# A change to a kernel

A Trainium2 kernel in Tile for eight cores. Each change is traced through the code before it is run; then its result is given, and at the end why.

## The inputs

From the reference program:

~~~python
D_MODEL = 1024
BATCH = 1
SEQ = 256
DEPTH = 2
N_A = DEPTH // 2
N_B = DEPTH - N_A
GLA_HEADS = 4
GLA_KD = D_MODEL // 2
GLA_VD = D_MODEL
GLA_DK = GLA_KD // GLA_HEADS
GLA_DV = GLA_VD // GLA_HEADS
GLA_RANK = 16
GLA_TAU = 16.0
GLA_CHUNK = 64
FOX_HEADS = 16
FOX_HEAD_DIM = 64
FOX_WIDTH = FOX_HEADS * FOX_HEAD_DIM
FOX_BLOCK = 128
D_FF = 2816
PLE_DIM = 256
LN_EPS = 1e-5
DEEPNORM_ALPHA = (2 * DEPTH) ** 0.25
DEEPNORM_BETA = (8 * DEPTH) ** -0.25
kernel_name = "yoco_gla_fox_macaron_deepnorm"
_drawn_inputs = setup_float32
def setup_float32(seed: int = 0) -> dict:
    key = jax.random.key(0)
    ks = jax.random.split(key, 32)
    f32 = jnp.float32
    def nrm(k, shape, fan_in, scale=1.0):
        return jax.random.normal(k, shape, f32) * (scale * fan_in ** -0.5)
    def gain(k, shape):
        return 1.0 + 0.02 * jax.random.normal(k, shape, f32)
    def bias(k, shape):
        return 0.02 * jax.random.normal(k, shape, f32)
    gla_in_width = 2 * GLA_KD + 2 * GLA_VD + GLA_RANK
    return {
        "x": jax.random.normal(ks[0], (BATCH, SEQ, D_MODEL), f32),
        "p": jax.random.normal(ks[1], (DEPTH, BATCH, SEQ, PLE_DIM), f32),
        "ffn1_w_in": nrm(ks[2], (DEPTH, D_MODEL, 2 * D_FF), D_MODEL),
        "ffn1_w_out": nrm(ks[3], (DEPTH, D_FF, D_MODEL), D_FF, DEEPNORM_BETA),
        "ln1_g": gain(ks[4], (DEPTH, D_MODEL)),
        "ln1_b": bias(ks[5], (DEPTH, D_MODEL)),
        "gla_w_in": nrm(ks[6], (N_A, D_MODEL, gla_in_width), D_MODEL),
        "gla_w_a2": nrm(ks[7], (N_A, GLA_RANK, GLA_KD), GLA_RANK),
        "gla_b_a": bias(ks[8], (N_A, GLA_KD)),
        "gla_gn_g": gain(ks[9], (N_A, GLA_VD)),
        "gla_gn_b": bias(ks[10], (N_A, GLA_VD)),
        "gla_w_o": nrm(ks[11], (N_A, GLA_VD, D_MODEL), GLA_VD, DEEPNORM_BETA),
        "fox_w_kvf": nrm(ks[12], (D_MODEL, 2 * FOX_WIDTH + FOX_HEADS), D_MODEL),
        "fox_b_f": 2.0 + 2.0 * jax.random.uniform(ks[13], (FOX_HEADS,), f32),
        "fox_w_in": nrm(ks[14], (N_B, D_MODEL, 2 * FOX_WIDTH), D_MODEL),
        "fox_w_o": nrm(ks[15], (N_B, FOX_WIDTH, D_MODEL), FOX_WIDTH, DEEPNORM_BETA),
        "ln2_g": gain(ks[16], (DEPTH, D_MODEL)),
        "ln2_b": bias(ks[17], (DEPTH, D_MODEL)),
        "ffn2_w_in": nrm(ks[18], (DEPTH, D_MODEL, 2 * D_FF), D_MODEL),
        "ffn2_w_out": nrm(ks[19], (DEPTH, D_FF, D_MODEL), D_FF, DEEPNORM_BETA),
        "ple_w_gate": nrm(ks[20], (DEPTH, D_MODEL, D_MODEL), D_MODEL),
        "ple_w_proj": nrm(ks[21], (DEPTH, PLE_DIM, D_MODEL), PLE_DIM, DEEPNORM_BETA),
        "ln3_g": gain(ks[22], (DEPTH, D_MODEL)),
        "ln3_b": bias(ks[23], (DEPTH, D_MODEL)),
    }
def setup_float32(seed=0):
    import zlib
    import numpy as np
    out = dict(_drawn_inputs(seed))
    spreads = {}
    factors = {'gla_w_a2': 2.913,
     'gla_b_a': 8.0,
     'gla_gn_g': 26.735,
     'gla_gn_b': 27.406,
     'fox_b_f': 30.576}
    for name, (base, spread) in spreads.items():
        noise = np.random.default_rng([zlib.crc32(name.encode()), seed]).standard_normal(out[name].shape)
        drawn = base * np.exp(spread * noise) if base else spread * noise
        out[name] = __import__('jax').numpy.asarray(drawn.astype(out[name].dtype))
    for name, factor in factors.items():
        out[name] = (out[name] * factor).astype(out[name].dtype)
    return out
def setup_inputs():
    return {k: jnp.asarray(v).astype(jnp.bfloat16) for k, v in setup_float32(0).items()}
~~~

## The kernel

This version passes the check below. Lines that stand in the diff are not repeated here, as marked.

~~~python
import heapq
from concourse import mybir
import concourse.bass as bass
from concourse.masks import make_identity, make_lower_triangular, make_upper_triangular
G = [list(range(8))]
AF = mybir.ActivationFunctionType
OP = mybir.AluOpType
BF = mybir.dt.bfloat16
F32 = mybir.dt.float32
I32 = mybir.dt.int32
CORES = ("core_a", "core_b", "hbm")
# ... lines 12 to 18 stand in the diff
        "ffn2_w_out": (None, CORES, None),
        "gla_w_o": (None, CORES, None),
        "fox_w_o": (None, CORES, None),
        "gla_gn_g": (None, CORES),
        "gla_gn_b": (None, CORES),
        "ple_w_gate": (None, None, CORES),
        "ple_w_proj": (None, None, CORES),
    }
class Kernel:
    def __init__(self, tc, ins, outs):
        self.tc, self.nc, self.ins, self.out = tc, tc.nc, ins, outs[0]
    def load(self, eng, out, in_):
        ins = eng.dma_start(out=out, in_=in_)
        lst = self.loads
        if eng is self.nc.sync and self.window and len(lst) >= self.window:
            self.tc.add_manual_dep(
                ins.ins, lst[-self.window].ins.name,
                mybir.DependencyInfo(mybir.DependencyClass.Sync, mybir.DependencyReason.DATA),
                reason="load window")
        if eng is self.nc.sync:
            lst.append(ins)
        return ins
    def load_ffn(self, name, l, w, wo):
        nc, ins = self.nc, self.ins
        src = ins[name + "_w_in"][l].rearrange("(p k) n -> p k n", p=128)
        for k in range(0, 8, 2):
            self.load(nc.sync, w[:, k:k + 2, 0, 0:352], src[:, k:k + 2, bass.ds(self.pS * 352, 352)])
            self.load(nc.sync, w[:, k:k + 2, 1, 0:352], src[:, k:k + 2, bass.ds(self.pS * 352 + 2816, 352)])
        so = ins[name + "_w_out"][l]
        for b in range(2):
            self.load(nc.sync, wo[:, b, :], so[b * 128:(b + 1) * 128, :])
        self.load(nc.sync, wo[0:96, 2, :], so[256:352, :])
    def build(self):
        tc, nc, ins = self.tc, self.nc, self.ins
        self.loads, self.window = [], 8
        with tc.sbuf_pool(name="const", bufs=1) as cp, tc.sbuf_pool(name="work", bufs=2) as wp, \
                tc.psum_pool(name="psum", bufs=1) as pp:
# ... lines 56 to 67 stand in the diff
            for i in range(3):
                for j, s in enumerate("gb"):
                    nc.scalar.dma_start(out=self.lnp[:, i, j, :, :], in_=ins[f"ln{i+1}_{s}"].rearrange("l (p k) -> p l k", p=128))
# ... lines 71 to 80 stand in the diff
            self.window = 4
            self.gq = T([128, 8, 128], BF, "gq")
            self.gk = T([128, 8, 128], BF, "gk")
            self.gr = T([128, 8, 128], BF, "gr")
            self.gv = T([128, 8, 256], BF, "gv")
            self.load(nc.sync, self.gr[:], gw[:, :, bass.ds(self.pS * 128 + 2048, 128)])
            self.load(nc.sync, self.gq[:], gw[:, :, bass.ds(hS * 128, 128)])
            self.load(nc.sync, self.gk[:], gw[:, :, bass.ds(hS * 128 + 512, 128)])
            for k in range(0, 8, 4):
                self.load(nc.sync, self.gv[:, k:k + 4], gw[:, k:k + 4, bass.ds(hS * 256 + 1024, 256)])
            self.gwo = T([128, 1024], BF, "gwo")
            self.load(nc.sync, self.gwo[:], ins["gla_w_o"][0])
            self.wgate = T([128, 2, 1024], BF, "wgate")
            self.wproj = T([128, 2, 256], BF, "wproj")
            self.p_sb = T([128, 2, 2, 256], BF, "p_sb")
            self.load(nc.sync, self.p_sb[:].rearrange("t l h n -> t (l h) n"), ins["p"].rearrange("l o (h t) n -> t (l o h) n", t=128))
            self.load(nc.sync, self.wproj[:], ins["ple_w_proj"].rearrange("l (p k) n -> p l (k n)", p=128))
            self.load(nc.sync, self.wgate[:, 0], ins["ple_w_gate"][0].rearrange("(p k) n -> p (k n)", p=128))
            self.load_ffn("ffn2", 0, self.ffw["20"], self.ffo["20"])
            fk = ins["fox_w_kvf"].rearrange("(p k) n -> p k n", p=128)
            fi = ins["fox_w_in"][0].rearrange("(p k) n -> p k n", p=128)
            self.fk = T([128, 8, 128], BF, "fk")
            self.fv = T([128, 8, 130], BF, "fv")
            self.fq = T([128, 8, 128], BF, "fq")
            self.fg = T([128, 8, 128], BF, "fg")
            self.fwo = T([128, 1024], BF, "fwo")
            self.bfr = T([128, 2], BF, "bfr")
            self.load(nc.sync, self.fv[:, :, 128:130], fk[:, :, bass.ds(self.pS * 2 + 2048, 2)])
            self.load(nc.sync, self.fv[:, :, 0:128], fk[:, :, bass.ds(self.pS * 128 + 1024, 128)])
            self.load(nc.sync, self.fk[:], fk[:, :, bass.ds(self.pS * 128, 128)])
            self.load(nc.sync, self.bfr[:], ins["fox_b_f"][bass.ds(self.pS * 2, 2)].unsqueeze(0).to_broadcast([128, 2]))
            self.load_ffn("ffn1", 1, self.ffw["11"], self.ffo["11"])
            self.load(nc.sync, self.fq[:], fi[:, :, bass.ds(self.pS * 128, 128)])
            self.load(nc.sync, self.fg[:], fi[:, :, bass.ds(self.pS * 128 + 1024, 128)])
            self.load(nc.sync, self.fwo[:], ins["fox_w_o"][0])
            self.load(nc.sync, self.wgate[:, 1], ins["ple_w_gate"][1].rearrange("(p k) n -> p (k n)", p=128))
# ... lines 117 to 122 stand in the diff
            identf = T([128, 128], F32, "identf")
            nc.vector.tensor_copy(identf[:], self.ident[:])
            hi = float(1.4140625)
# ... lines 126 to 131 stand in the diff
            nc.vector.tensor_tensor(self.selw[:], iv[:, 0:4, :], iv[:, 4:8, :], op=OP.add)
            nc.vector.tensor_tensor(self.selw[:, 0:2, :], self.selw[:, 0:2, :], self.selw[:, 2:4, :], op=OP.add)
# ... lines 134 to 139 stand in the diff
            nc.gpsimd.memset(self.tri[:], 1.0)
            nc.gpsimd.affine_select(out=self.tri[:, 0:128], in_=self.tri[:, 0:128], compare_op=OP.is_ge, fill=0.0,
                                    base=0, pattern=[[1, 128]], channel_multiplier=-1)
            self.neg = T([128, 128], BF, "neg")
            nc.gpsimd.memset(self.neg[:], 0.0)
            nc.gpsimd.affine_select(out=self.neg[:], in_=self.neg[:], compare_op=OP.is_ge, fill=NEG,
                                    base=0, pattern=[[-1, 128]], channel_multiplier=1)
            self.rmask = T([128, 128], F32, "rmask")
# ... lines 148 to 190 stand in the diff
        while q:
            t, i = heapq.heappop(q)
            try:
                dt = next(gens[i])
# ... lines 195 to 256 stand in the diff
        pT = self.sb([128, 2, 128], BF, "pT", h)
        tp = self.ps([128, 2, 128], BF, "ptp", "T")
# ... lines 259 to 265 stand in the diff
            nc.tensor.matmul(zp[:, 1, :], pT[:, kb, :], self.wproj[:, l, kb * 128:(kb + 1) * 128], start=(kb == 0), stop=(kb == 1))
        th = self.sb([128, 128], F32, "plth", h)
        nc.scalar.activation(th[:], zp[:, 0, :], AF.Tanh, scale=0.5)
        pl = self.sb([128, 128], BF, "pl", h)
        nc.vector.scalar_tensor_tensor(pl[:], th[:], 1.0, zp[:, 1, :], op0=OP.add, op1=OP.mult)
# ... lines 271 to 325 stand in the diff
        sem = cc.sems[(s * 2 + h) * 2 + 1]
        ev = self.ag[s][h]
        n = cc.remote_dma_broadcast_einops(ev[:], xn[:].rearrange("p t k -> p (t k)"), remote_sem=sem, repeat="R p f -> S p R f")
        cc.wait_inc(sem, n, acquire=[ev[:]])
# ... lines 330 to 515 stand in the diff
    Kernel(tc, ins, outs).build()
~~~

## The check

Each version is built for the chip and then run in the instruction-level simulator with its race detector on. The run must end, and the outputs must be finite and agree with the reference within bounds. A version can fail by a data race, a semaphore race, a deadlock, NaN or inf, wrong values, a read of memory that it has not written, or a refusal by the build. The simulator fills memory that was never written with NaN and refuses most reads of bytes that still belong to an earlier tile. Tile gives a tile its slot at its first write; tiles of one tag take their slots in the order in which the code first writes them, while other ready work may be reordered; a deadlock over slots is found when the kernel is built.

## Change 1, to the kernel above

~~~diff
--- before.py
+++ after.py
@@ -12,7 +12,8 @@
 ALPHA = 4.0 ** 0.25
 EPS = 1e-5
 NEG = -1.0e9
-MAN = False
+OFF = 5.5
+SETL, SETS = "natural_log_exp_and_others", "silu_and_others"
 def input_shard_spec():
     return {
         "ffn1_w_out": (None, CORES, None),
@@ -56,12 +57,12 @@
             self.cp, self.wp, self.pp = cp, wp, pp
             T = lambda shape, dt, name: cp.tile(shape, dt, name=name)
             self.pS = nc.sync.partition_id()
-            x_sb = [T([128, 1024], BF, f"x_sb{h}") for h in range(2)]
+            x_sb = [self.sb([128, 1024], BF, "part", h) for h in range(2)]
             for h in range(2):
                 nc.scalar.dma_start(out=x_sb[h][:], in_=ins["x"][0, h * 128:(h + 1) * 128, :])
             self.ffw, self.ffo = {}, {}
             for key in ("10", "20", "11", "21"):
-                self.ffw[key] = T([128, 8, 2, 384], BF, f"ffw{key}")
+                self.ffw[key] = T([128, 8, 2, 352], BF, f"ffw{key}")
                 self.ffo[key] = T([128, 3, 1024], BF, f"ffo{key}")
             self.load_ffn("ffn1", 0, self.ffw["10"], self.ffo["10"])
             self.lnp = T([128, 3, 2, 2, 8], BF, "lnp")
@@ -71,10 +72,11 @@
             gw = ins["gla_w_in"][0].rearrange("(p k) n -> p k n", p=128)
             self.wa = T([128, 8, 16], BF, "wa")
             self.load(nc.sync, self.wa[:], gw[:, :, 3072:3088])
-            self.wa2 = T([17, 128], BF, "wa2")
+            self.wa2 = T([16, 128], BF, "wa2")
+            self.ba = T([1, 128], BF, "ba")
             hS = self.pS // 2
             self.load(nc.sync, self.wa2[0:16, :], ins["gla_w_a2"][0][:, bass.ds(hS * 128, 128)])
-            self.load(nc.sync, self.wa2[16:17, :], ins["gla_b_a"][:, bass.ds(hS * 128, 128)])
+            self.load(nc.sync, self.ba[:], ins["gla_b_a"][:, bass.ds(hS * 128, 128)])
             self.gn = T([128, 2], BF, "gn")
             self.load(nc.sync, self.gn[:, 0:1], ins["gla_gn_g"].rearrange("o p -> p o"))
             self.load(nc.sync, self.gn[:, 1:2], ins["gla_gn_b"].rearrange("o p -> p o"))
@@ -117,6 +119,8 @@
             self.load_ffn("ffn2", 1, self.ffw["21"], self.ffo["21"])
             self.pV = nc.vector.partition_id()
             self.pT = nc.tensor.partition_id()
+            warm = T([128, 512], BF, "warm")
+            nc.vector.memset(warm[:], 0.0)
             self.ident = T([128, 128], BF, "ident")
             make_identity(nc, self.ident[:])
             self.ident2 = T([128, 3, 128], BF, "ident2")
@@ -126,6 +130,9 @@
             nc.vector.tensor_scalar(self.ident2[:, 0, :], identf[:], hi, None, op0=OP.mult)
             nc.vector.tensor_scalar(self.ident2[:, 1, :], identf[:], ALPHA - hi, None, op0=OP.mult)
             nc.vector.tensor_scalar(self.ident2[:, 2, :], identf[:], 0.5, None, op0=OP.mult)
+            self.own = T([128, 2, 128], BF, "own")
+            nc.vector.memset(self.own[:], 0.0)
+            nc.vector.tensor_copy(self.own[:, bass.ds(self.pV // 4, 1), :], self.ident2[:, 2:3, :])
             self.sel = T([128, 16], BF, "sel")
             self.selw = T([128, 4, 16], F32, "selw")
             iv = identf[:].rearrange("p (j t) -> p j t", t=16)
@@ -134,6 +141,10 @@
             nc.vector.tensor_tensor(self.sel[:], self.selw[:, 0, :], self.selw[:, 1, :], op=OP.add)
             self.ones = T([128, 128], BF, "ones")
             nc.vector.memset(self.ones[:], 1.0 / 1024.0)
+            self.one = T([1, 128], BF, "one")
+            nc.vector.memset(self.one[:], 1.0)
+            self.eps = T([128, 1], F32, "eps")
+            nc.vector.memset(self.eps[:], EPS)
             self.zeros = T([128, 64], BF, "zeros")
             nc.vector.memset(self.zeros[:], 0.0)
             self.tri = T([128, 256], BF, "tri")
@@ -148,43 +159,48 @@
             nc.gpsimd.memset(self.rmask[:], 1.0)
             nc.gpsimd.memset(self.rmask[:, 0:1], 0.0)
             nc.gpsimd.memset(self.rmask[:, 64:65], 0.0)
-            for key in ("10", "20", "11", "21"):
-                nc.gpsimd.memset(self.ffw[key][:, :, :, 352:384], 0.0)
+            self.jV = (self.pV % 2) * 128
+            self.lnf = T([128, 3, 2, 2, 8], F32, "lnf")
+            nc.vector.tensor_scalar(self.lnf[:, :, 0], self.lnp[:, :, 0], 0.375, None, op0=OP.mult)
+            nc.vector.tensor_copy(self.lnf[:, :, 1], self.lnp[:, :, 1])
             self.gnf = T([128, 2], F32, "gnf")
-            nc.gpsimd.tensor_copy(self.gnf[:], self.gn[:])
             self.bff = T([128, 2], F32, "bff")
-            nc.gpsimd.tensor_copy(self.bff[:], self.bfr[:])
-            self.jV = nc.vector.snap((self.pV % 2) * 128) if False else (self.pV % 2) * 128
-            self.lnf = T([128, 3, 2, 2, 8], F32, "lnf")
-            nc.gpsimd.tensor_copy(self.lnf[:], self.lnp[:])
             self.a2a = [[T([128, 1024], BF, f"a2a{s}_{h}") for h in range(2)] for s in range(6)]
             self.ag = [[T([128, 8, 128], BF, f"ag{s}_{h}") for h in range(2)] for s in range(6)]
             shared = [t[:] for s in range(6) for h in range(2) for t in (self.a2a[s][h], self.ag[s][h])]
             self.kT = T([128, 256], BF, "kT")
             self.vS = [T([128, 128], BF, f"vS{h}") for h in range(2)]
-            self.nl = [T([128, 2, 2], BF, f"nl{h}") for h in range(2)]
+            self.nl = T([128, 2, 2, 2], BF, "nl")
+            self.fl = T([128, 2, 2], F32, "fl")
             self.gstate = T([128, 256], BF, "gstate")
+            self.wz = T([128, 8, 128], BF, "wz")
+            self.stage = [0, 0]
+            E = mybir.EngineType
             with tc.collective(replica_groups=G, shared_outs=shared, sems=24) as cc:
                 self.cc = cc
-                self.x0 = []
-                self.xown = [None, None]
-                for h in range(2):
-                    x0 = T([128, 8, 128], BF, f"x0T{h}")
-                    for k4 in range(2):
-                        ps = pp.tile([128, 4, 128], BF, name="xtp", tag="gu", bufs=4)
-                        for k in range(4):
-                            nc.tensor.transpose(ps[:, k, :], x_sb[h][:, k4 * 4 + k::8], self.ident[:])
-                        if k4 == 0:
-                            nc.vector.tensor_copy(x0[:, 0:4, :], ps[:])
-                        else:
-                            nc.scalar.copy(x0[:, 4:8, :], ps[:])
-                    xo = T([128, 16, 8], BF, f"xown{h}")
-                    nc.vector.tensor_copy(xo[:].rearrange("p t k -> p k t"), x0[:, :, bass.ds(self.pV * 16, 16)])
-                    self.x0.append(x0)
-                    self.xown[h] = xo
-                self.xs = [(lambda k, h=h: self.x0[h][:, k, :]) for h in range(2)]
-                self.pTt = [[None, None], [None, None]]
-                self.merge([self.half(0), self.half(1)], [0.0, 0.01])
+                with tc.manual_schedule(engines={E.PE, E.Activation, E.DVE, E.Pool}):
+                    nc.scalar.preload_act_table_set(SETS)
+                    wps = self.ps([128, 512], F32, "warmp", "T")
+                    for i in range(7):
+                        nc.tensor.matmul(wps[:], warm[:, 0:128], warm[:], start=True, stop=True)
+                    self.x0 = []
+                    self.xown = [None, None]
+                    for h in range(2):
+                        x0 = T([128, 8, 128], BF, f"x0T{h}")
+                        for k4 in range(2):
+                            ps = self.ps([128, 4, 128], BF, "xtp", f"{'XZ'[k4]}{h}")
+                            for k in range(4):
+                                nc.tensor.transpose(ps[:, k, :], x_sb[h][:, k4 * 4 + k::8], self.ident[:])
+                            if k4 == 0:
+                                nc.vector.tensor_copy(x0[:, 0:4, :], ps[:])
+                            else:
+                                nc.scalar.copy(x0[:, 4:8, :], ps[:])
+                        xo = T([128, 16, 8], BF, f"xown{h}")
+                        nc.vector.tensor_copy(xo[:].rearrange("p t k -> p k t"), x0[:, :, bass.ds(self.pV * 16, 16)])
+                        self.x0.append(x0)
+                        self.xown[h] = xo
+                    self.xs = [(lambda k, h=h: self.x0[h][:, k, :]) for h in range(2)]
+                    self.merge([self.half(0), self.half(1), self.prep()], [0.0, OFF + 1.9, 6.0])
     def merge(self, gens, starts):
         q = [(s, i) for i, s in enumerate(starts)]
         heapq.heapify(q)
@@ -195,62 +211,101 @@
                 heapq.heappush(q, (t + dt, i))
             except StopIteration:
                 pass
+    def prep(self):
+        nc = self.nc
+        nc.gpsimd.tensor_copy(self.gnf[:], self.gn[:])
+        nc.gpsimd.tensor_copy(self.bff[:], self.bfr[:])
+        tp = self.ps([16, 8, 128], BF, "wtp", "T")
+        for k in range(8):
+            nc.tensor.transpose(tp[:, k, :], self.wa[:, k, :], self.ident[:])
+        waT = self.sb([16, 8, 128], BF, "waT", 0)
+        nc.vector.tensor_copy(waT[:], tp[:])
+        yield 0.8
+        for z in range(2):
+            wp = self.ps([128, 4, 128], F32, "wzp", "T")
+            for k in range(4):
+                nc.tensor.matmul(wp[:, k, :], waT[:, z * 4 + k, :], self.wa2[0:16, :], start=True, stop=True)
+            nc.scalar.copy(self.wz[:, z * 4:z * 4 + 4, :], wp[:])
+            yield 0.8
     def half(self, h):
-        yield from self.ffn(h, "10")
+        yield from self.ffn(h, "10", first=True)
+        if h == 1:
+            self.nc.scalar.preload_act_table_set(SETL)
         yield from self.reduce_ln(h, 0, 0, 0)
         yield from self.gla(h)
+        if h == 1:
+            self.nc.scalar.preload_act_table_set(SETS)
         yield from self.reduce_ln(h, 1, 1, 0)
         yield from self.ffn(h, "20", ple=0)
         yield from self.reduce_ln(h, 2, 2, 0)
-        yield from self.kvf(h)
-        yield from self.ffn(h, "11")
+        yield from self.ffn(h, "11", kvf=True)
         yield from self.reduce_ln(h, 3, 0, 1)
         yield from self.fox(h)
+        if h == 1:
+            self.nc.scalar.preload_act_table_set(SETS)
         yield from self.reduce_ln(h, 4, 1, 1)
         yield from self.ffn(h, "21", ple=1)
         yield from self.reduce_ln(h, 5, 2, 1)
         yield from self.store(h)
     def ps(self, shape, dt, name, tag):
-        bufs = {"gu": 4, "Y": 1, "S": 1, "T": 1}[tag]
-        return self.pp.tile(shape, dt, name=name, tag=tag, bufs=bufs)
+        return self.pp.tile(shape, dt, name=name, tag=tag, bufs=1)
     def sb(self, shape, dt, name, h):
         return self.wp.tile(shape, dt, name=name, tag=name + f"_{h}", bufs=1)
-    def ffn(self, h, key, ple=None):
+    def ffn(self, h, key, ple=None, first=False, kvf=False):
         nc = self.nc
         w, wo, xs = self.ffw[key], self.ffo[key], self.xs[h]
-        g = self.ps([128, 3, 128], F32, "ffg", "gu")
-        u = self.ps([128, 3, 128], F32, "ffu", "gu")
-        for k in range(8):
+        sil, hT = [None] * 3, [None] * 3
+        M = (128, 128, 96)
+        sil = [self.sb([128, 128], F32, f"sil{b}", h) for b in range(3)]
+        hT = [self.sb([128, 128], BF, f"hT{b}", h) for b in range(3)]
+        def up(ps, j, b, k, start, stop):
+            c = slice(b * 128, b * 128 + M[b])
+            nc.tensor.matmul(ps[0:M[b], j, :], w[:, k, 0, c], xs(k), start=start, stop=False)
+            nc.tensor.matmul(ps[0:M[b], j + 1, :], w[:, k, 1, c], xs(k), start=False, stop=stop)
+        def act(ps, j, b):
+            m = M[b]
+            nc.scalar.activation(sil[b][0:m], ps[0:m, j, :], AF.Silu)
+            nc.vector.scalar_tensor_tensor(hT[b][0:m], sil[b][0:m], 0.5, ps[0:m, j + 1, :], op0=OP.mult, op1=OP.mult)
+        if first and h == 0:
+            X = self.ps([128, 4, 128], F32, "ffx", f"X{h}")
+            Z = self.ps([128, 2, 128], F32, "ffz", f"Z{h}")
+            for k in range(8):
+                up(Z, 0, 1, k, k == 0, k == 7)
+                for b in ((0, 2) if k < 7 else (2, 0)):
+                    up(X, b, b, k, k + b == 0, k == 7 and b == 0)
+                if k % 2:
+                    yield 1.0
+            act(Z, 0, 1)
+            act(X, 0, 0)
+            yield 0.6
+            act(X, 2, 2)
+            order = (1, 0, 2)
+        else:
             for b in range(3):
-                nc.tensor.matmul(g[:, b, :], w[:, k, 0, b * 128:(b + 1) * 128], xs(k), start=(k + b == 0), stop=(k + b == 9))
-                nc.tensor.matmul(u[:, b, :], w[:, k, 1, b * 128:(b + 1) * 128], xs(k), start=(k + b == 0), stop=(k + b == 9))
-            if k == 3:
-                yield 1.3
-        sil = self.sb([128, 3, 128], F32, "sil", h)
-        nc.scalar.activation(sil[:], g[:], AF.Silu)
-        hT = self.sb([128, 3, 128], BF, "hT", h)
-        nc.vector.scalar_tensor_tensor(hT[:], sil[:], 0.5, u[:], op0=OP.mult, op1=OP.mult)
-        yield 1.3
+                ps = self.ps([128, 2, 128], F32, "ffx", f"{'XZX'[b]}{h}")
+                for k in range(8):
+                    up(ps, 0, b, k, k == 0, k == 7)
+                act(ps, 0, b)
+                yield 0.9
+            order = (0, 1, 2)
         if ple is not None:
             pl = self.ple(h, ple)
-        Y = self.ps([128, 1024], F32, "Y", "Y")
-        def mm(n, b):
-            K = 128 if b < 2 else 96
-            nc.tensor.matmul(Y[:, n * 512:(n + 1) * 512], hT[0:K, b, :], wo[0:K, b, n * 512:(n + 1) * 512],
-                             start=(b == 0), stop=(b == 2))
-        if ple is None:
+            yield 0.3
+        if kvf:
+            self.kvf_f(h)
+        Y = [self.ps([128, 512], F32, f"Y{n}", f"Y{n}") for n in range(2)]
+        for i, b in enumerate(order):
+            if i == 2 and ple is not None:
+                for n in range(2):
+                    nc.tensor.matmul(Y[n][:, bass.ds((self.pT % 4) * 128, 128)], self.own[:, n, :], pl[:], start=False, stop=False)
             for n in range(2):
-                for b in range(3):
-                    mm(n, b)
-        else:
-            for n in range(2):
-                mm(n, 0)
-                mm(n, 1)
-            nc.tensor.matmul(Y[:, bass.ds(self.pT * 128, 128)], self.ident2[:, 2, :], pl[:], start=False, stop=False)
-            mm(0, 2)
-            mm(1, 2)
-        self.evac_send(h, Y)
-        yield 3.5
+                nc.tensor.matmul(Y[n][:], hT[b][0:M[b]], wo[0:M[b], b, n * 512:(n + 1) * 512], start=(i == 0), stop=(i == 2))
+            yield 0.45
+        if kvf and h == 1:
+            nc.scalar.preload_act_table_set(SETL)
+        yield from self.evac_send(h, Y)
+        if kvf:
+            self.kvf(h)
     def ple(self, h, l):
         nc = self.nc
         xs = self.xs[h]
@@ -259,7 +314,7 @@
         for kb in range(2):
             nc.tensor.transpose(tp[:, kb, :], self.p_sb[:, l, h, kb::2], self.ident[:])
         nc.vector.tensor_copy(pT[:], tp[:])
-        zp = self.ps([128, 2, 128], F32, "zp", "gu")
+        zp = self.ps([128, 2, 128], F32, "zp", "T")
         for k in range(8):
             nc.tensor.matmul(zp[:, 0, :], xs(k), self.wgate[:, l, k * 128:(k + 1) * 128], start=(k == 0), stop=(k == 7))
         for kb in range(2):
@@ -271,55 +326,56 @@
         return pl
     def evac_send(self, h, Y):
         nc, cc = self.nc, self.cc
-        s = self.stage[h] if hasattr(self, "stage") else None
-        if not hasattr(self, "stage"):
-            self.stage = [0, 0]
-            s = 0
+        s = self.stage[h]
         part = self.sb([128, 1024], BF, f"part", h)
-        nc.vector.tensor_copy(part[:, 0:512], Y[:, 0:512])
-        nc.scalar.copy(part[:, 512:1024], Y[:, 512:1024])
+        nc.vector.tensor_copy(part[:, 0:512], Y[0][:])
+        nc.scalar.copy(part[:, 512:1024], Y[1][:])
         sem = cc.sems[(s * 2 + h) * 2]
         recv = self.a2a[s][h]
         n = cc.remote_dma_broadcast_einops(recv[:], part[:], remote_sem=sem, rearrange="R (S t) f -> S (R t) f")
         cc.wait_inc(sem, n, acquire=[recv[:]])
-    def rsqrt(self, v, n, name, h):
-        nc = self.nc
-        y = self.sb([128, n], F32, name + "y", h)
-        t = self.sb([128, n], F32, name + "t", h)
-        nc.vector.tensor_scalar(y[:].bitcast(I32), v.bitcast(I32), -0.5, 1597463007.0, op0=OP.mult, op1=OP.add)
-        for _ in range(3):
-            nc.vector.tensor_tensor(t[:], y[:], y[:], op=OP.mult)
-            nc.vector.scalar_tensor_tensor(t[:], t[:], -0.5, v, op0=OP.mult, op1=OP.mult)
-            nc.vector.scalar_tensor_tensor(y[:], t[:], 1.5, y[:], op0=OP.add, op1=OP.mult)
-        return y
+        yield 0.6
     def reduce_ln(self, h, s, i, l):
         nc, cc = self.nc, self.cc
         recv = self.a2a[s][h]
-        S = self.ps([128, 128], F32, "lnS", "S")
+        S = self.ps([128, 160], F32, "lnS", "S")
         xo = self.xown[h][:].rearrange("p t k -> p (t k)")
-        nc.tensor.matmul(S[:], self.ident2[:, 0, :], xo, start=True, stop=False)
-        nc.tensor.matmul(S[:], self.ident2[:, 1, :], xo, start=False, stop=False)
-        for k in range(8):
-            nc.tensor.matmul(S[:, k::8], recv[:, k::8], self.sel[:], start=False, stop=(k == 7))
+        nc.tensor.matmul(S[:, 0:128], self.ident2[:, 0, :], xo, start=True, stop=False)
+        nc.tensor.matmul(S[:, 0:128], self.ident2[:, 1, :], xo, start=False, stop=False)
+        yield 1.4
+        for k in range(8):
+            nc.tensor.matmul(S[:, k:128:8], recv[:, k::8], self.sel[:], start=False, stop=(k == 7))
+        yield 0.3
         rr = self.sb([128, 2, 128], BF, "rr", h)
-        nc.vector.tensor_copy(rr[:, 0, :], S[:])
-        nc.scalar.activation(rr[:, 1, :], S[:], AF.Square)
-        st = self.ps([128, 2, 16], F32, "lnst", "T")
-        for k in range(8):
-            nc.tensor.matmul(st[:], self.ones[:], rr[:, :, k::8], start=(k == 0), stop=(k == 7))
-        mv = self.sb([128, 2, 16], F32, "mv", h)
-        nc.vector.tensor_copy(mv[:], st[:])
-        v = self.sb([128, 16], F32, "lnv", h)
-        nc.vector.tensor_tensor(v[:], mv[:, 0, :], mv[:, 0, :], op=OP.mult)
-        nc.vector.tensor_tensor(v[:], mv[:, 1, :], v[:], op=OP.subtract)
-        nc.vector.tensor_scalar(v[:], v[:], 0.0, EPS, op0=OP.max, op1=OP.add)
-        y = self.rsqrt(v[:], 16, "lnr", h)
-        d = self.sb([128, 16, 8], F32, "lnd", h)
+        nc.vector.tensor_copy(rr[:, 0, :], S[:, 0:128])
+        nc.vector.tensor_tensor(rr[:, 1, :], S[:, 0:128], rr[:, 0, :], op=OP.mult)
+        yield 0.5
+        st = S[:, 128:160].rearrange("p (a t) -> p a t", a=2)
+        for k in range(8):
+            nc.tensor.matmul(st, self.ones[:], rr[:, :, k::8], start=(k == 0), stop=(k == 7))
+        yield 0.4
         bc = lambda a: a.unsqueeze(2).to_broadcast([128, 16, 8])
         bk = lambda a: a.unsqueeze(1).to_broadcast([128, 16, 8])
-        nc.vector.tensor_tensor(d[:], S[:].rearrange("p (t k) -> p t k", k=8), bc(mv[:, 0, :]), op=OP.subtract)
-        nc.vector.tensor_tensor(d[:], d[:], bc(y[:]), op=OP.mult)
-        nc.vector.tensor_tensor(d[:], d[:], bk(self.lnf[:, i, 0, l, :]), op=OP.mult)
+        q = self.sb([128, 6, 16], F32, "lnq", h)
+        t0, v, y0, t, w, p = (q[:, j, :] for j in range(6))
+        y = self.sb([128, 16], F32, "lny", h)
+        d = self.sb([128, 16, 8], F32, "lnd", h)
+        dg = self.sb([128, 16, 8], F32, "lndg", h)
+        mu = self.sb([128, 16], F32, "lnmu", h)
+        nc.vector.tensor_copy(mu[:], st[:, 0])
+        nc.vector.tensor_tensor(t0, mu[:], mu[:], op=OP.mult)
+        nc.vector.scalar_tensor_tensor(v, st[:, 1], EPS, t0, op0=OP.add, op1=OP.subtract)
+        nc.vector.tensor_tensor(d[:], S[:, 0:128].rearrange("p (t k) -> p t k", k=8), bc(mu[:]), op=OP.subtract)
+        yield 0.5
+        nc.vector.tensor_scalar(y0.bitcast(I32), v.bitcast(I32), -0.5, 1597463007.0, op0=OP.mult, op1=OP.add)
+        nc.vector.tensor_tensor(t, y0, y0, op=OP.mult)
+        nc.vector.tensor_tensor(dg[:], d[:], bk(self.lnf[:, i, 0, l, :]), op=OP.mult)
+        nc.vector.tensor_tensor(w, t, v, op=OP.mult)
+        yield 0.6
+        nc.vector.scalar_tensor_tensor(p, w, -10.0 / 3.0, w, op0=OP.add, op1=OP.mult)
+        nc.vector.scalar_tensor_tensor(y[:], p, 5.0, y0, op0=OP.add, op1=OP.mult)
+        yield 0.4
+        nc.vector.tensor_tensor(d[:], dg[:], bc(y[:]), op=OP.mult)
         xn = self.cp.tile([128, 16, 8], BF, name=f"xn{s}_{h}")
         nc.vector.tensor_tensor(xn[:], d[:], bk(self.lnf[:, i, 1, l, :]), op=OP.add)
         self.xown[h] = xn
@@ -330,186 +386,217 @@
         evf = ev[:].rearrange("p r f -> p (r f)")
         self.xs[h] = lambda k: evf[:, k::8]
         self.stage[h] = s + 1
-        yield 4.0
-    def logsig(self, out, src, shape, h, name):
+        yield 0.6 + 1.4
+    def softplus_na(self, src, shape, h, name):
         nc = self.nc
         a = self.sb(shape, F32, name + "a", h)
         nc.scalar.activation(a[:], src, AF.Abs)
         nc.scalar.activation(a[:], a[:], AF.Exp, scale=-1.0)
         nc.scalar.activation(a[:], a[:], AF.Ln, bias=1.0)
-        nc.vector.scalar_tensor_tensor(out, src, 0.0, a[:], op0=OP.min, op1=OP.subtract)
+        return a
     def gla(self, h):
         nc, xs = self.nc, self.xs[h]
-        ap = self.ps([16, 128], F32, "alr", "T")
-        for k in range(8):
-            nc.tensor.matmul(ap[:], self.wa[:, k, :], xs(k), start=(k == 0), stop=(k == 7))
-        alr = self.sb([17, 128], BF, "alrs", h)
-        nc.vector.memset(alr[:], 1.0)
-        nc.vector.tensor_copy(alr[0:16, :], ap[:])
-        zr = self.ps([128, 2, 128], F32, "zr", "gu")
-        for k in range(8):
-            nc.tensor.matmul(zr[:, 1, :], self.gr[:, k, :], xs(k), start=(k == 0), stop=(k == 7))
-        nc.tensor.matmul(zr[:, 0, :], self.wa2[:], alr[:], start=True, stop=True)
-        nc.scalar.preload_act_table_set("natural_log_exp_and_others")
+        X, Z, TT = f"X{h}", f"Z{h}", "T"
+        zr = self.ps([128, 2, 128], F32, "zr", X)
+        nc.tensor.matmul(zr[:, 0, :], self.ba[:], self.one[:], start=True, stop=False)
+        for k in range(8):
+            nc.tensor.matmul(zr[:, 0, :], self.wz[:, k, :], xs(k), start=False, stop=False)
+        for k in range(8):
+            nc.tensor.matmul(zr[:, 1, :], self.gr[:, k, :], xs(k), start=False, stop=(k == 7))
+        yield 0.95
         la = self.sb([128, 2, 128], F32, "la", h)
-        self.logsig(la[:], zr[:], [128, 2, 128], h, "gl")
-        qk = self.ps([128, 2, 128], F32, "gqk", "gu")
-        for k in range(8):
-            nc.tensor.matmul(qk[:, 0, :], self.gq[:, k, :], xs(k), start=(k == 0), stop=(k == 7))
-        for k in range(8):
-            nc.tensor.matmul(qk[:, 1, :], self.gk[:, k, :], xs(k), start=(k == 0), stop=(k == 7))
-        vp = self.ps([128, 256], F32, "gvp", "gu")
-        for k in range(8):
-            nc.tensor.matmul(vp[:], xs(k), self.gv[:, k, :], start=(k == 0), stop=(k == 7))
-        v = self.sb([128, 256], BF, "gv", h)
-        nc.vector.tensor_copy(v[:], vp[:])
-        yield 2.5
+        a = self.softplus_na(zr[:], [128, 2, 128], h, "gl")
+        qkv = self.ps([128, 4, 128], F32, "gqk", Z)
+        qk, vp = qkv[:, 0:2, :], qkv[:, 2:4, :].rearrange("p a b -> p (a b)")
+        for k in range(8):
+            nc.tensor.matmul(qk[:, 0, :], self.gq[:, k, :], xs(k), start=(k == 0), stop=False)
+        for k in range(8):
+            nc.tensor.matmul(qk[:, 1, :], self.gk[:, k, :], xs(k), start=False, stop=(k == 7))
+        yield 0.9
+        for k in range(8):
+            nc.tensor.matmul(vp, xs(k), self.gv[:, k, :], start=(k == 0), stop=(k == 7))
+        nc.vector.scalar_tensor_tensor(la[:], zr[:], 0.0, a[:], op0=OP.min, op1=OP.subtract)
+        yield 0.4
         c = self.sb([128, 128], F32, "gc", h)
         nc.vector.tensor_tensor_scan(c[:], self.rmask[:], la[:, 0, :], 0.0, op0=OP.mult, op1=OP.add)
-        E = self.sb([128, 3, 128], F32, "gE", h)
+        sg = self.sb([128, 128], F32, "gsg", h)
+        nc.scalar.activation(sg[:], la[:, 1, :], AF.Exp)
+        yield 0.4
+        E = [self.sb([128, 128], F32, f"gE{j}", h) for j in range(3)]
         l16 = self.sb([128, 2], F32, "gl16", h)
         nc.vector.tensor_scalar(l16[:], c[:, 63::64], 1.0 / 16, None, op0=OP.mult)
-        nc.scalar.activation(E[:, 0, :], c[:], AF.Exp, scale=1.0 / 16)
-        nc.scalar.activation(E[:, 1, :], c[:], AF.Exp, scale=-1.0 / 16)
+        v = self.sb([128, 256], BF, "gv", h)
+        nc.vector.tensor_copy(v[:], vp)
+        nc.scalar.activation(E[0][:], c[:], AF.Exp, scale=1.0 / 16)
+        nc.scalar.activation(E[1][:], c[:], AF.Exp, scale=-1.0 / 16)
+        yield 0.45
         nchunk = 2 if h == 0 else 1
         for j in range(nchunk):
-            nc.scalar.activation(E[:, 2, j * 64:(j + 1) * 64], c[:, j * 64:(j + 1) * 64], AF.Exp, bias=l16[:, j:j + 1], scale=-1.0 / 16)
-        sg = self.sb([128, 128], F32, "gsg", h)
-        nc.scalar.activation(sg[:], la[:, 1, :], AF.Exp)
+            nc.scalar.activation(E[2][:, j * 64:(j + 1) * 64], c[:, j * 64:(j + 1) * 64], AF.Exp, bias=l16[:, j:j + 1], scale=-1.0 / 16)
         qd = self.sb([128, 128], BF, "gqd", h)
         ki = self.sb([128, 128], BF, "gki", h)
         ks = self.sb([128, 128], BF, "gks", h)
-        nc.vector.scalar_tensor_tensor(qd[:], qk[:, 0, :], 128.0 ** -0.5, E[:, 0, :], op0=OP.mult, op1=OP.mult)
-        nc.vector.tensor_tensor(ki[:], qk[:, 1, :], E[:, 1, :], op=OP.mult)
+        nc.vector.scalar_tensor_tensor(qd[:], qk[:, 0, :], 128.0 ** -0.5, E[0][:], op0=OP.mult, op1=OP.mult)
+        nc.vector.tensor_tensor(ki[:], qk[:, 1, :], E[1][:], op=OP.mult)
+        yield 0.4
         W = 64 * nchunk
-        nc.vector.tensor_tensor(ks[:, 0:W], qk[:, 1, 0:W], E[:, 2, 0:W], op=OP.mult)
-        at = self.ps([128, 128], F32, "gat", "T")
+        nc.vector.tensor_tensor(ks[:, 0:W], qk[:, 1, 0:W], E[2][:, 0:W], op=OP.mult)
+        sr = self.sb([128, 2, 128], F32, "gsr", h)
+        nc.vector.tensor_tensor(sr[:, 0, :], zr[:, 1, :], sg[:], op=OP.mult)
+        at = self.ps([128, 128], F32, "gat", TT)
         nc.tensor.matmul(at[64:128, 0:64], self.zeros[:], qd[:, 0:64], start=True, stop=True)
         nc.tensor.matmul(at[0:64, 0:64], ki[:, 0:64], qd[:, 0:64], start=True, stop=True)
+        nc.tensor.matmul(at[64:128, 64:128], ki[:, 64:128], qd[:, 64:128], start=True, stop=True)
         nc.tensor.matmul(at[0:64, 64:128], ks[:, 0:64], qd[:, 64:128], start=True, stop=True)
-        nc.tensor.matmul(at[64:128, 64:128], ki[:, 64:128], qd[:, 64:128], start=True, stop=True)
+        yield 0.35
         aT = self.sb([128, 128], BF, "gaT", h)
         nc.vector.tensor_tensor(aT[:], at[:], self.tri[:, 0:128], op=OP.mult)
-        sr = self.sb([128, 128], F32, "gsr", h)
-        nc.vector.tensor_tensor(sr[:], zr[:, 1, :], sg[:], op=OP.mult)
-        o = self.ps([128, 256], F32, "go", "gu")
         if h == 1:
             q3 = self.sb([128, 64], BF, "gq3", h)
-            nc.vector.tensor_scalar(q3[:], qd[:, 64:128], E[:, 0, 63:64], None, op0=OP.mult)
+            nc.vector.tensor_scalar(q3[:], qd[:, 64:128], E[0][:, 63:64], None, op0=OP.mult)
+        nc.vector.tensor_scalar(sr[:, 1, :], sr[:, 0, :], self.gnf[:, 1:2], None, op0=OP.mult)
+        nc.vector.tensor_scalar(sr[:, 0, :], sr[:, 0, :], self.gnf[:, 0:1], None, op0=OP.mult)
+        yield 0.3
+        o = self.ps([128, 256], F32, "go", X)
         nc.tensor.matmul(o[:], aT[:], v[:], start=True, stop=(h == 0))
         if h == 1:
             nc.tensor.matmul(o[0:64, :], qd[:, 0:64], self.gstate[:], start=False, stop=True)
             nc.tensor.matmul(o[64:128, :], q3[:], self.gstate[:], start=False, stop=True)
+        yield 0.35
         bs = self.sb([128, 6], F32, "gbs", h)
         nc.vector.bn_stats(bs[:], o[:])
         mv = self.sb([128, 2], F32, "gmv", h)
         nc.vector.bn_aggr(mv[:], bs[:])
-        ve = self.sb([128, 1], F32, "gve", h)
-        nc.vector.tensor_scalar(ve[:], mv[:, 1:2], EPS, None, op0=OP.add)
-        y = self.rsqrt(ve[:], 1, "gnr", h)
+        yield 0.6
+        y = self.sb([128, 1], F32, "gny", h)
+        nc.scalar.activation(y[:], mv[:, 1:2], AF.Ln, bias=self.eps[:])
+        nc.scalar.activation(y[:], y[:], AF.Exp, scale=-0.5)
+        yield 0.6
         on = self.sb([128, 128], BF, "gon", h)
         nc.vector.tensor_scalar(on[:], o[:, bass.ds(self.jV, 128)], mv[:, 0:1], y[:], op0=OP.subtract, op1=OP.mult)
-        tp = self.ps([128, 128], BF, "gtp", "T")
+        yield 0.3
+        tp = self.ps([128, 128], BF, "gtp", TT)
         nc.tensor.transpose(tp[:], on[:], self.ident[:])
+        yield 0.2
         t1 = self.sb([128, 128], F32, "gt1", h)
-        nc.vector.tensor_scalar(t1[:], tp[:], self.gnf[:, 0:1], self.gnf[:, 1:2], op0=OP.mult, op1=OP.add)
+        nc.vector.tensor_tensor(t1[:], tp[:], sr[:, 0, :], op=OP.mult)
         og = self.sb([128, 128], BF, "gog", h)
-        nc.vector.tensor_tensor(og[:], t1[:], sr[:], op=OP.mult)
-        Y = self.ps([128, 1024], F32, "Y", "Y")
+        nc.vector.tensor_tensor(og[:], t1[:], sr[:, 1, :], op=OP.add)
+        yield 0.55
+        Y = [self.ps([128, 512], F32, f"Y{n}", f"Y{n}") for n in range(2)]
         for n in range(2):
-            nc.tensor.matmul(Y[:, n * 512:(n + 1) * 512], og[:], self.gwo[:, n * 512:(n + 1) * 512], start=True, stop=True)
-        self.evac_send(h, Y)
+            nc.tensor.matmul(Y[n][:], og[:], self.gwo[:, n * 512:(n + 1) * 512], start=True, stop=True)
+        yield 0.45
+        yield from self.evac_send(h, Y)
         if h == 0:
             kst = self.sb([128, 128], BF, "gkst", h)
-            nc.vector.tensor_scalar(kst[:, 0:64], ks[:, 0:64], E[:, 0, 127:128], None, op0=OP.mult)
+            nc.vector.tensor_scalar(kst[:, 0:64], ks[:, 0:64], E[0][:, 127:128], None, op0=OP.mult)
             nc.vector.tensor_copy(kst[:, 64:128], ks[:, 64:128])
-            tk = self.ps([128, 128], BF, "gtk", "T")
+            tk = self.ps([128, 128], BF, "gtk", TT)
             nc.tensor.transpose(tk[:], kst[:], self.ident[:])
             kT = self.sb([128, 128], BF, "gkT", h)
             nc.vector.tensor_copy(kT[:], tk[:])
-            gs = self.ps([128, 256], F32, "gs", "gu")
+            gs = self.ps([128, 256], F32, "gs", Z)
             nc.tensor.matmul(gs[:], kT[:], v[:], start=True, stop=True)
             nc.vector.tensor_copy(self.gstate[:], gs[:])
-        yield 6.0
+    def kvf_f(self, h):
+        nc, xs = self.nc, self.xs[h]
+        fp = self.ps([128, 2], F32, "ffp", "T")
+        for k in range(8):
+            nc.tensor.matmul(fp[:], xs(k), self.fv[:, k, 128:130], start=(k == 0), stop=(k == 7))
+        nc.vector.tensor_tensor(self.fl[:, h, :], fp[:], self.bff[:], op=OP.add)
     def kvf(self, h):
         nc, xs = self.nc, self.xs[h]
-        kv = self.ps([128, 258], F32, "fkv", "gu")
-        for k in range(8):
-            nc.tensor.matmul(kv[:, 128:258], xs(k), self.fv[:, k, :], start=(k == 0), stop=(k == 7))
-        for k in range(8):
-            nc.tensor.matmul(kv[:, 0:128], self.fk[:, k, :], xs(k), start=(k == 0), stop=(k == 7))
-        nc.vector.tensor_copy(self.vS[h][:], kv[:, 128:256])
-        nc.vector.tensor_copy(self.kT[:, h * 128:(h + 1) * 128], kv[:, 0:128])
-        fl = self.sb([128, 2], F32, "fl", h)
-        nc.vector.tensor_tensor(fl[:], kv[:, 256:258], self.bff[:], op=OP.add)
-        lf = self.sb([128, 2], F32, "lf", h)
-        nc.scalar.preload_act_table_set("natural_log_exp_and_others")
-        self.logsig(lf[:], fl[:], [128, 2], h, "fl_")
-        nc.vector.tensor_scalar(self.nl[h][:, :, 0], lf[:], -1.0, None, op0=OP.mult)
-        nc.vector.scalar_tensor_tensor(self.nl[h][:, :, 1], lf[:], -1.0, self.nl[h][:, :, 0], op0=OP.mult, op1=OP.subtract)
-        yield 1.0
+        if h == 1:
+            a = self.softplus_na(self.fl[:], [128, 2, 2], h, "fl_")
+            lf = self.sb([128, 2, 2], F32, "lf", h)
+            nc.vector.scalar_tensor_tensor(lf[:], self.fl[:], 0.0, a[:], op0=OP.min, op1=OP.subtract)
+            nc.vector.tensor_scalar(self.nl[:, :, :, 0], lf[:], -1.0, None, op0=OP.mult)
+            nc.vector.scalar_tensor_tensor(self.nl[:, :, :, 1], lf[:], -1.0, self.nl[:, :, :, 0], op0=OP.mult, op1=OP.subtract)
+        kv = self.ps([128, 256], F32, "fkv", f"Z{h}")
+        for k in range(8):
+            nc.tensor.matmul(kv[:, 128:256], xs(k), self.fv[:, k, 0:128], start=(k == 0), stop=False)
+        for k in range(8):
+            nc.tensor.matmul(kv[:, 0:128], self.fk[:, k, :], xs(k), start=False, stop=(k == 7))
+        nc.scalar.copy(self.vS[h][:], kv[:, 128:256])
+        nc.scalar.copy(self.kT[:, h * 128:(h + 1) * 128], kv[:, 0:128])
     def fox(self, h):
         nc, xs = self.nc, self.xs[h]
         nk = 128 * (h + 1)
-        qg = self.ps([128, 2, 128], F32, "fqg", "gu")
+        nl = self.nl
+        qg = self.ps([128, 2, 128], F32, "fqg", "T")
         for k in range(8):
             nc.tensor.matmul(qg[:, 0, :], self.fq[:, k, :], xs(k), start=(k == 0), stop=(k == 7))
         qT = self.sb([128, 128], BF, "fqT", h)
         nc.vector.tensor_scalar(qT[:], qg[:, 0, :], 0.125, None, op0=OP.mult)
-        Ls = [self.ps([128, 256], F32, f"fL{e}", "gu") for e in range(2)]
+        Ls = [self.ps([128, 256], F32, f"fL{e}", f"{'XZ'[e]}{h}") for e in range(2)]
+        kw = dict(start=False, stop=False)
         for e in range(2):
             L = Ls[e]
-            kw = dict(start=False, stop=False)
-            nc.tensor.matmul(L[:, 0:nk], self.nl[0][:, e, 0:1].to_broadcast([128, 128]), self.tri[:, 0:nk], start=True, stop=False)
-            nc.tensor.matmul(L[:, 0:nk], self.nl[0][:, e, 1:2].to_broadcast([128, 128]), self.tri[:, 0:nk], **kw)
+            nc.tensor.matmul(L[:, 0:nk], nl[:, 0, e, 0:1].to_broadcast([128, 128]), self.tri[:, 0:nk], start=True, stop=False)
+            nc.tensor.matmul(L[:, 0:nk], nl[:, 0, e, 1:2].to_broadcast([128, 128]), self.tri[:, 0:nk], **kw)
             if h == 1:
                 for z in range(2):
-                    nc.tensor.matmul(L[:, 128:256], self.nl[1][:, e, z:z + 1].to_broadcast([128, 128]), self.tri[:, 0:128], **kw)
+                    nc.tensor.matmul(L[:, 128:256], nl[:, 1, e, z:z + 1].to_broadcast([128, 128]), self.tri[:, 0:128], **kw)
             nc.tensor.matmul(L[:, nk - 128:nk], self.ident[:], self.neg[:], **kw)
-            nc.tensor.matmul(L[:, 0:nk], qT[e * 64:(e + 1) * 64, :], self.kT[e * 64:(e + 1) * 64, 0:nk], start=False, stop=True)
+        for e in range(2):
+            nc.tensor.matmul(Ls[e][:, 0:nk], qT[e * 64:(e + 1) * 64, :], self.kT[e * 64:(e + 1) * 64, 0:nk], start=False, stop=True)
+        yield 1.3
         for k in range(8):
             nc.tensor.matmul(qg[:, 1, :], self.fg[:, k, :], xs(k), start=(k == 0), stop=(k == 7))
-        th = self.sb([128, 128], F32, "fth", h)
-        nc.scalar.activation(th[:], qg[:, 1, :], AF.Tanh, scale=0.5)
-        yield 1.5
         nm = self.sb([128, 2], F32, "fnm", h)
         for e in range(2):
             nc.vector.tensor_reduce(nm[:, e:e + 1], Ls[e][:, 0:nk], axis=mybir.AxisListType.X, op=OP.max, negate=True)
-        P = self.sb([128, 2, 256], BF, "fP", h)
-        rs = self.sb([128, 2], F32, "frs", h)
+        yield 0.4
+        P = [self.sb([128, 256], BF, f"fP{e}", h) for e in range(2)]
+        rs = [self.sb([128, 1], F32, f"frs{e}", h) for e in range(2)]
+        rc = [self.sb([128, 1], F32, f"frc{e}", h) for e in range(2)]
+        Pn = [self.sb([128, 256], BF, f"fPn{e}", h) for e in range(2)]
         for e in range(2):
-            nc.scalar.activation(P[:, e, 0:nk], Ls[e][:, 0:nk], AF.Exp, bias=nm[:, e:e + 1], accum_out=rs[:, e:e + 1])
-        rc = self.sb([128, 2], F32, "frc", h)
-        nc.vector.reciprocal(rc[:], rs[:])
-        Pn = self.sb([128, 2, 256], BF, "fPn", h)
+            nc.scalar.activation(P[e][:, 0:nk], Ls[e][:, 0:nk], AF.Exp, bias=nm[:, e:e + 1], accum_out=rs[e][:])
+        yield 0.6
         for e in range(2):
-            nc.vector.tensor_scalar(Pn[:, e, 0:nk], P[:, e, 0:nk], rc[:, e:e + 1], 0.5, op0=OP.mult, op1=OP.mult)
+            nc.vector.reciprocal(rc[e][:], rs[e][:])
+            nc.vector.tensor_scalar(Pn[e][:, 0:nk], P[e][:, 0:nk], rc[e][:], None, op0=OP.mult)
+        yield 0.4
         nb = nk // 128
-        tp = self.ps([128, 2, nb, 128], BF, "ftp", "gu")
+        tp = self.ps([128, 2, nb, 128], BF, "ftp", f"X{h}")
         PT = self.sb([128, 2, nb, 128], BF, "fPT", h)
         for e in range(2):
             for b in range(nb):
-                nc.tensor.transpose(tp[:, e, b, :], Pn[:, e, b * 128:(b + 1) * 128], self.ident[:])
+                nc.tensor.transpose(tp[:, e, b, :], Pn[e][:, b * 128:(b + 1) * 128], self.ident[:])
         nc.vector.tensor_copy(PT[:], tp[:])
-        oT = self.ps([128, 128], F32, "foT", "T")
+        a = self.softplus_na(qg[:, 1, :], [128, 128], h, "fg_")
+        lg = self.sb([128, 128], F32, "flg", h)
+        nc.vector.scalar_tensor_tensor(lg[:], qg[:, 1, :], 0.0, a[:], op0=OP.min, op1=OP.subtract)
+        sg = self.sb([128, 128], F32, "fsg", h)
+        nc.scalar.activation(sg[:], lg[:], AF.Exp)
+        yield 0.6
+        oT = self.ps([128, 128], F32, "foT", f"Z{h}")
         for e in range(2):
             for b in range(nb):
                 nc.tensor.matmul(oT[e * 64:(e + 1) * 64, :], self.vS[b][:, e * 64:(e + 1) * 64], PT[:, e, b, :], start=(b == 0), stop=(b == nb - 1))
+        yield 0.3
         og = self.sb([128, 128], BF, "fog", h)
-        nc.vector.scalar_tensor_tensor(og[:], th[:], 1.0, oT[:], op0=OP.add, op1=OP.mult)
-        Y = self.ps([128, 1024], F32, "Y", "Y")
+        nc.vector.tensor_tensor(og[:], sg[:], oT[:], op=OP.mult)
+        yield 0.35
+        Y = [self.ps([128, 512], F32, f"Y{n}", f"Y{n}") for n in range(2)]
         for n in range(2):
-            nc.tensor.matmul(Y[:, n * 512:(n + 1) * 512], og[:], self.fwo[:, n * 512:(n + 1) * 512], start=True, stop=True)
-        self.evac_send(h, Y)
-        yield 5.0
+            nc.tensor.matmul(Y[n][:], og[:], self.fwo[:, n * 512:(n + 1) * 512], start=True, stop=True)
+        yield 0.45
+        yield from self.evac_send(h, Y)
     def store(self, h):
         nc, xs = self.nc, self.xs[h]
-        ps = self.ps([128, 8, 128], BF, "stp", "S")
-        for k in range(8):
-            nc.tensor.transpose(ps[:, k, :], xs(k), self.ident[:])
         o = self.sb([128, 128, 8], BF, "part", h)
-        nc.vector.tensor_copy(o[:, 0:64, :], ps[:, :, 0:64].rearrange("t k p -> t p k"))
-        nc.scalar.copy(o[:, 64:128, :], ps[:, :, 64:128].rearrange("t k p -> t p k"))
+        for z in range(2):
+            ps = self.ps([128, 4, 128], BF, "stp", f"{'XZ'[z]}{h}")
+            for k in range(4):
+                nc.tensor.transpose(ps[:, k, :], xs(z * 4 + k), self.ident[:])
+            dst = o[:, :, z * 4:z * 4 + 4].rearrange("t p k -> t k p")
+            if z == 0:
+                nc.vector.tensor_copy(dst, ps[:])
+            else:
+                nc.scalar.copy(dst, ps[:])
         nc.sync.dma_start(out=self.out[0, h * 128:(h + 1) * 128, :], in_=o[:].rearrange("t p k -> t (p k)"))
         yield 1.0
 def kernel(tc, ins, outs):
~~~

### Trace

1. The diff hunk by hunk.
- Header: `MAN` goes; `OFF`, `SETL`, `SETS` come.
- Inputs: `x_sb` moves to the work tags `part_0/1`; `ffw*` narrows from 384 to 352 columns.
- `wa2` is cut to 16 rows; the bias gets its own tile `ba`.
- Constants `warm`, `own`, `one`, `eps`, `wz`, `fl` are added and the two `nl` tiles become one; the `lnf` gain is scaled by 0.375.
- The main body goes under `tc.manual_schedule` for PE, Activation, DVE and Pool, with three generators.
- PSUM tags become X0, Z0, X1, Z1, T, S, Y0, Y1, one buffer each.
- `ffn`, `evac_send`, `reduce_ln`, `gla`, `fox` are rewritten with more yields; `ple`, `kvf`, `store` are changed too.

2. PSUM space. There are eight tags of one buffer. Among the largest tiles are `ffx` [128,4,128] F32 at 2048 B, `Y0`/`Y1` at 2048 B, `warmp` at 2048 B and `wtp` [16,8,128] BF at 2048 B. Each is one bank, so eight of eight are used. It fits exactly.

3. SBUF in bytes per partition, each tile rounded up to 32.
Constants: `ffw` 45056, `ffo` 24576, `lnp` to `gn` 992 (`lnp` 192, `wa`, `wa2`, `ba` 256 each, `gn` 32), GLA and PLE weights 19456, FoX weights 10304. Subtotal 100384.
`warm` to `rmask` add 5312, `lnf`, `gnf`, `bff` 448, `a2a` and `ag` 49152. Subtotal 155296.
`kT`, `vS`, `nl`, `fl`, `gstate` 1600, `wz` 2048, `x0T` 4096, `xown` 512, twelve `xn` 3072. Total 166624.
Work, half 0: 23328 including `waT` 2048. Half 1: 21472. Total 44800.
Sum: 211424. The Trainium skill's SBUF page gives 224 KiB less 16 KiB of descriptor scratch, about 208 KiB. The margin is about 1,400 B: tight, but inside.

4. Under a fixed order, can a one-buffer tag deadlock? A tile live across a yield, with the other half writing the same tag meanwhile, would make PE wait on work queued behind it. `merge` is run by hand.
Half 0: `ffn` segments at 0, 1, 2, 3, 4, 4.6, 5.05, 5.5; evacuation at 5.95; S first written at 6.55, last read (`d`) 1.4+0.3+0.5+0.4 later at 9.15; xn sent at 10.65; `gla` at 12.65.
Half 1 starts at 7.4: Y from 10.1 to 11.45, S from 12.05 to 14.65, `gla` at 18.15.
S continues: half 0 20.45–23.05, half 1 25.95–28.55, half 0 31.5–34.1, half 1 37.0–39.6, then 42.25–44.85, 47.75–50.35, 53.35–55.95, 58.85–61.45, 64.4–67.0, 69.9 on. No two overlap.

5. Same question for T. `prep` uses T at 6.0, 6.8 and 7.6, and each tile is finished within its segment. `gat`: half 0 16.15–16.5, half 1 21.65–22.0. `gtp`: 18.65–18.85 and 24.15–24.35. `gtk` lies inside 20.45. `ple` and `kvf_f` close inside one segment (29.25, 34.75, 40.3, 45.8, 62.15, 67.65).
The long one is `fqg`: half 0 48.35–51.05, half 1 53.85–56.55. In the first span half 1 is in `reduce_ln`; in the second half 0 is too. Neither uses T.
Y spans: 4.6–5.95, 10.1–11.45, 19.4–19.85, 24.9–25.35, 29.55–30.9, 35.05–36.4, 40.3–41.65, 45.8–47.15, 52.3–52.75, 57.8–58.25, 62.45–63.8, 67.95–69.3. Disjoint.

6. X and Z belong to one half each. `go` takes X after `zr` is last read by `sr`, which is coded earlier. `gs` takes Z after the reads of `qk` and `vp`. `ftp` takes X after the Exp of `Ls[0]`, and `foT` takes Z after the Exp of `Ls[1]`. In `ffn`, the b=2 tile returns to X after `act(ps, 0, 0)`, coded two segments earlier. No cycle forms.

7. Do reads across generators follow their writes? `wz` is written at 6.8 and 7.6, read at 12.65. `gnf` is written at 6.0, read at 16.5. `gstate` is written at 20.45, read at 22.3. `nl` is written by half 1 at 47.75 and first read by half 0's `fox` at 48.35: a 0.6 gap, but in the right order. `fl[:, 0]` comes at 40.3 and `fl[:, 1]` at 45.8, both before 47.75. `vS` and `kT` of half 0 come at 42.25.

8. Activation tables: SETL at 12.05 precedes the softplus at 13.6; SETS at 25.95 precedes the Silu at 26.55; SETL at 47.15; SETS at 58.85 precedes 59.45. The Silu of half 1's "11" ends at 44.9. Order agrees.

9. Written bits. In half 0's first `ffn`, X's only start is at k=0, b=0, on 128 rows, so the bank is cleared; columns j=1, 2, 3 overwrite, then add. `zr`: the bias matmul starts, and `zr[:, 1]` finds clear bits. `fkv` works likewise with one start.
`lnS`: `st` starts in the same bank while `S[:, 0:128]` is still needed. The Trainium skill's PSUM page says a start clears bits and not data, and nothing accumulates into those columns afterwards, so `d` reads intact sums. `st` needs both halves of `rr`, so DVE has finished its reads before PE writes the bank.
`gat`: each block is one start/stop matmul; later clears cost nothing.

10. The PLE term: `own[:, pV // 4]` holds 0.5·I, the other block is zero. The add goes to `Y[n][:, (pT % 4) * 128 ...]` for both n before the last block. Core 5: n=1, columns 128–255, which is 640 overall = 5·128. Right; n=0 adds zero.

11. Is the new rsqrt right? y0·(w² − 10/3·w + 5) with 0.375 in the gain gives y0·(15 − 10w + 3w²)/8, the third-order step. A 3.4% seed error leaves about 1e-4. `lnf[:, :, 0]` scales gains only; biases are copied. The square becomes S·bf16(S), a rounding error of ordinary size, with EPS added before mu² is taken off.

12. Algebra of `gla`: `wz[:, k]` = waT[:, k].T @ wa2, so wz.T @ xs gives the two-step projection; `ba` with `one` adds the bias (K=1). (tp·g + b)·s becomes tp·sr0 + sr1, and sr1 is formed before sr0 is overwritten. In `fox` 0.5·(1 + tanh) becomes a true sigmoid, and the 0.5 leaves `Pn`. Both agree.

13. Unwritten bytes? `ffw` is read only to column 352, all loaded, so the removed memset was for columns that are gone. `hT[2]` is read on 96 rows only. `ks` and `E[2]` in half 1 are read on 0:64 only. `wa2[0:16]` is fully loaded. `part` is written over `x_sb` only after the transposes. Clean.

14. Operand rules: each new DVE operation has at most one PSUM tensor (`la`, `lg`, `rr[:, 1]`, `t1`, `og`). Pool copies SBUF tiles only. The row tiles for e=0 and e=1 write different banks, X and Z. Transposes have even counts in bf16. `store` writes all k through z=0 and z=1.

15. Weighing. No fault was found. The riskiest points are the fixed order with single slots, where `nl` is closed by half 1's `kvf` at 47.75 before 48.35 and `fqg` by `yield 1.3` and what follows ending at 51.05, and the SBUF margin of about 1,400 B. The code inside `cc` and `manual_schedule` is not printed. The forecast is that it passes.

Verdict before the run: it passes the check (chance of passing: 82 in 100).

### Result

The version passed the check.

## Why change 1 passed

A near version deadlocked:

~~~text
concourse.bass_interp.DeadlockException: Deadlock detected!
Tile gtp_741 (needed by I-742, InstMatmult from kernel.py::479) is waiting for a slot of tag 'T' of pool 'psum' (bufs=1); all of that tag's slots are held by gvp_725.
If the tiles on a line above must be live at the same time, raise bufs= for their tag or give some of them another tag.
Core 0, ins I-744, InstTensorTensor from kernel.py::482 deadlocked waiting for instruction I-742, InstMatmult from kernel.py::479 to complete in instruction I-744
Core 0, ins I-746, InstTensorTensor from kernel.py::484 deadlocked waiting for instruction I-744, InstTensorTensor from kernel.py::482 to complete in instruction I-746
[cut]
~~~

From that version to this one:

~~~diff
--- before.py
+++ after.py
@@ -201,5 +201,5 @@
                         self.xown[h] = xo
                     self.xs = [(lambda k, h=h: self.x0[h][:, k, :]) for h in range(2)]
-                    self.merge([self.half(0), self.half(1), self.prep()], [0.0, OFF, 7.0])
+                    self.merge([self.half(0), self.half(1), self.prep()], [0.0, OFF + 1.9, 6.0])
     def merge(self, gens, starts):
         q = [(s, i) for i, s in enumerate(starts)]
@@ -272,6 +272,6 @@
             for k in range(8):
                 up(Z, 0, 1, k, k == 0, k == 7)
-                up(X, 0, 0, k, k == 0, False)
-                up(X, 2, 2, k, False, k == 7)
+                for b in ((0, 2) if k < 7 else (2, 0)):
+                    up(X, b, b, k, k + b == 0, k == 7 and b == 0)
                 if k % 2:
                     yield 1.0
@@ -407,5 +407,6 @@
         la = self.sb([128, 2, 128], F32, "la", h)
         a = self.softplus_na(zr[:], [128, 2, 128], h, "gl")
-        qk = self.ps([128, 2, 128], F32, "gqk", Z)
+        qkv = self.ps([128, 4, 128], F32, "gqk", Z)
+        qk, vp = qkv[:, 0:2, :], qkv[:, 2:4, :].rearrange("p a b -> p (a b)")
         for k in range(8):
             nc.tensor.matmul(qk[:, 0, :], self.gq[:, k, :], xs(k), start=(k == 0), stop=False)
@@ -413,7 +414,6 @@
             nc.tensor.matmul(qk[:, 1, :], self.gk[:, k, :], xs(k), start=False, stop=(k == 7))
         yield 0.9
-        vp = self.ps([128, 256], F32, "gvp", TT)
-        for k in range(8):
-            nc.tensor.matmul(vp[:], xs(k), self.gv[:, k, :], start=(k == 0), stop=(k == 7))
+        for k in range(8):
+            nc.tensor.matmul(vp, xs(k), self.gv[:, k, :], start=(k == 0), stop=(k == 7))
         nc.vector.scalar_tensor_tensor(la[:], zr[:], 0.0, a[:], op0=OP.min, op1=OP.subtract)
         yield 0.4
@@ -427,5 +427,5 @@
         nc.vector.tensor_scalar(l16[:], c[:, 63::64], 1.0 / 16, None, op0=OP.mult)
         v = self.sb([128, 256], BF, "gv", h)
-        nc.vector.tensor_copy(v[:], vp[:])
+        nc.vector.tensor_copy(v[:], vp)
         nc.scalar.activation(E[0][:], c[:], AF.Exp, scale=1.0 / 16)
         nc.scalar.activation(E[1][:], c[:], AF.Exp, scale=-1.0 / 16)
~~~

The near version broke at a one-buffer PSUM tag whose tile lives across a yield, because `manual_schedule` fixes the order on PE and DVE while `merge` mixes the halves.

In the near version `vp = self.ps([128, 256], F32, "gvp", TT)` held T from its matmuls until `nc.vector.tensor_copy(v[:], vp[:])`, two yields later. Summing the printed yields with `OFF` as half 1's start, half 1 writes `gvp` at 18.1 and copies it at 18.9. Half 0's `gtp` is coded at 18.65, and `t1`, which reads it, at 18.85. The transpose waits for T, `t1` waits for the transpose, and the copy that frees T stands behind `t1` on DVE. The message prints the first two links: `gtp_741` waits for the slot held by `gvp_725`, and I-744 waits for I-742; the third follows from the coded order. The `gvp` is half 1's: half 0 writes its `gat` to T after its own `gvp` and before `gtp`, so its own `gvp` cannot still hold the one slot.

Now `qkv = self.ps([128, 4, 128], F32, "gqk", Z)` puts `vp` in the half's own Z bank. The start 7.4 alone would not do: `gvp` would span 20.0 to 20.8, across half 0's `gtk` at 20.45 (not run). The `vp` start clears bits over finished `qk` sums; the PSUM page says data stays.

On a chip. No chip run of this version is shown, and a pass in the simulator leaves that open.

The trace in hindsight. The forecast was right. Steps 4 to 6 decided it: recounted from the yields, the S, T and Y spans stand, and step 6 has `gs` take Z after the reads of `vp`. Step 3 also recounts to 211424 bytes. Step 9 leaves out some starts inside a bank that holds finished sums: `vp` at k=0 over `qk`, and likewise those of `zp[:, 1]`, `qg[:, 1]` and the later blocks of `wzp`; the values passed. Step 2 leaves `gqk` and `wzp`, also 2048 B, out of its list of the largest tiles, which does not change its count of banks. The result settles the close margins for the check: the 0.6 gap before `nl` is read and the about 1,400 bytes left in SBUF. Step 15 admits that the code behind `manual_schedule` is not printed.

To carry over. When generators are merged into a fixed engine order over one-buffer PSUM tags, sum the yields and check that no tile of a shared tag is still unread when the other generator first writes that tag.
